# A change to a kernel

A Trainium2 kernel in Tile. Each change is traced through the code before it is run; then its result is given, and at the end why.

## The inputs

From the reference program:

~~~python
D_MODEL = 1024
BATCH = 1
SEQ = 512
DEPTH = 2
MEM_LEN = 256
MIX_WIDTH = D_MODEL
A_WIDTH = MIX_WIDTH // 2
HGRN_HEAD_DIM = 128
HGRN_HEADS = A_WIDTH // HGRN_HEAD_DIM
HGRN_CHUNK = 64
B_WIDTH = MIX_WIDTH - A_WIDTH
CONV_WIDTH = 31
C_WIDTH = MIX_WIDTH // 2
MOBA_HEAD_DIM = 64
MOBA_HEADS = C_WIDTH // MOBA_HEAD_DIM
MOBA_BLOCK = 256
MOBA_TOPK = 3
MOBA_QCHUNK = 64
D_WIDTH = MIX_WIDTH - C_WIDTH
SGU_CHUNK = 128
SGU_GROUPS = 4
SGU_GROUP_DIM = D_WIDTH // SGU_GROUPS
XA_HEADS = 4
XA_HEAD_DIM = D_MODEL // XA_HEADS
FFN_HIDDEN = ((-(-8 * D_MODEL // 3) + 255) // 256) * 256
EVEN_IN = 4 * A_WIDTH + 2 * B_WIDTH
ODD_IN = 3 * C_WIDTH + 2 * D_WIDTH
N_EVEN = (DEPTH + 1) // 2
N_ODD = DEPTH // 2
EPS = 1e-6
kernel_name = 'hybrid_hgrn2_conv_moba_sgu_trunk'
_first_inputs = setup_inputs
_narrow_inputs = setup_inputs
~~~

The reference program's inputs, by name, type and shape:

~~~text
x: float32 [1, 512, 1024]
mem: float32 [1, 256, 1024]
norm_mix: float32 [2, 1024]
norm_xattn: float32 [2, 1024]
norm_ffn: float32 [2, 1024]
mem_norm: float32 [1024]
final_norm: float32 [1024]
w_in_ab: float32 [1, 1024, 3072]
w_out_ab: float32 [1, 1024, 1024]
hgrn_lower_bounds: float32 [3, 512]
hgrn_out_norm: float32 [1, 512]
conv_dw_w: float32 [1, 31, 512]
conv_dw_b: float32 [1, 512]
conv_ln_g: float32 [1, 512]
conv_ln_b: float32 [1, 512]
w_in_cd: float32 [1, 1024, 2560]
w_out_cd: float32 [1, 1024, 1024]
sgu_ln_g: float32 [1, 512]
sgu_ln_b: float32 [1, 512]
sgu_w: float32 [1, 4, 128, 128]
sgu_b: float32 [1, 4, 128]
xa_wq: float32 [2, 1024, 1024]
xa_wkv: float32 [2, 1024, 2048]
xa_wo: float32 [2, 1024, 1024]
ffn_w_in: float32 [2, 1024, 5632]
ffn_w_out: float32 [2, 2816, 1024]
~~~

## The kernel

This version passes the check below. Parts that the changes do not touch are left out, as marked.

~~~python
from contextlib import ExitStack, nullcontext
import concourse.bass as bass
import concourse.tile as tile
from concourse import mybir
from concourse.masks import make_identity
from concourse._compat import with_exitstack
F32 = mybir.dt.float32
F32R = mybir.dt.float32r
I32 = mybir.dt.int32
AF = mybir.ActivationFunctionType
ALU = mybir.AluOpType
AX = mybir.AxisListType
P = 128
D = 1024
KT = D // P
T = 512
NT = T // P
MEM = 256
NM = MEM // P
FH = 2816
COLUMNS, _at = {}, 0
for _name, _n in (("norm_mix", 16), ("norm_xattn", 16), ("norm_ffn", 16), ("mem_norm", 8), ("final_norm", 8),
                  ("hgrn_out_norm", 4), ("conv_dw_b", 4), ("conv_ln_g", 4), ("conv_ln_b", 4), ("sgu_ln_g", 4),
                  ("sgu_ln_b", 4), ("conv_dw_w", 124)):
    COLUMNS[_name] = _at
    _at += _n
EPS = 1e-6
NEG = -3.0e38
SLOTS = 90
RAW_AHEAD = 8
SPLIT_AHEAD = 4
SPLIT_AHEAD_S = 6
SUM_AHEAD = 3
RAW_LIVE = 20
WARM = 2
POOL_CONV = 2
POOL_TAP = 1.8
DVE_TAP = 1.0
Z_LAG = 4
MOBA_S = 1.3
MOBA_T = 1.75
MOBA_LAG = 4
MOBA_AHEAD = 2
HGRN_LAG = 0
XA_Q = 1.5
XA_PV = 2.5
MOBA_O = 0.5
MOBA_PV = 3
SUM_LAG = 5.5
A_CONV = -100
A_Z = -50
A_HGRN = 100
A_MEM = -100
A_NORM = 100
class Inert:
    def __getattr__(self, name):
        return self
    def __call__(self, *args, **kwargs):
        return self
    def __getitem__(self, key):
        return self
class _Joined:
    def __init__(self, a, b):
        self.a, self.b = a, b
    def __len__(self):
        return len(self.a) + len(self.b)
    def __getitem__(self, k):
        if isinstance(k, slice):
            return (self.a + self.b)[k]
        return self.a[k] if k < len(self.a) else self.b[k - len(self.a)]
    def __iter__(self):
        return iter(self.a + self.b)
    def __contains__(self, x):
        return x in self.a or x in self.b
class Trunk:
    def __init__(self, ctx, tc, a, out, units=None):
        self.a, self.out = a, out
        self.dry = units is None
        self.units = [] if self.dry else units
        self.loads, self.raw, self.parts, self.kept = [], {}, [], {}
        self.split_at, self.load_at, self.sum_at, self.live = 0, 0, 0, 0
        self.n, self.streams, self.now, self.n_strassen = 0, [], 0.0, 0
        self.moba_done = 0
        if self.dry:
            self.nc = self.const = self.resid = self.big = self.small = Inert()
            self.psum = self.nc
            return
        self.tc, self.nc = tc, tc.nc
        pool = lambda name, bufs, **k: ctx.enter_context(tc.tile_pool(name=name, bufs=bufs, **k))
        self.const = pool("const", 1)
        self.resid = pool("resid", 1)
        self.big = pool("big", SLOTS)
        self.small = pool("small", 8)
        self.psum = pool("psum", 8, space=bass.MemoryType.PSUM)
    def uid(self, s):
        self.n += 1
        return f"{s}_{self.n}"
    def t(self, s, dt=F32):
        return self.big.tile([P, T], dt, tag="b", name=self.uid(s))
    def pair(self, s):
        return self.t(s + "h", F32R), self.t(s + "l", F32R)
    def ps(self, s):
        return self.psum.tile([P, 512], F32, tag="p", name=self.uid(s))
    def sm(self, s, n, dt=F32):
        return self.small.tile([P, n], dt, tag=f"s{n}", name=self.uid(s))
    def ahead(self, n):
        return nullcontext() if self.dry or not n else self.tc.high_priority(offset=n)
    def weave(self, stream, wait=0, ahead=0):
        self.streams.append([stream, self.now + wait, ahead])
    def tick(self, us):
        self.now += us
        for s in list(self.streams):
            if s[1] <= self.now:
                try:
                    with self.ahead(s[2]):
                        s[1] = self.now + (next(s[0]) or 0)
                except StopIteration:
                    self.streams.remove(s)
    def until(self, done):
        while not done():
            self.tick(0.5)
    def mm3(self, out, lhs, rhs, start, stop):
        seq = ((lhs[0], rhs[0]), (lhs[0], rhs[1]), (lhs[1], rhs[0]))
        for i, (w, x) in enumerate(seq):
            self.nc.tensor.matmul(out, lhsT=w, rhs=x, start=start and i == 0, stop=stop and i == 2,
                                  skip_group_check=True)
    def mm(self, out, lhs, rhs, start=True, stop=True):
        self.nc.tensor.matmul(out, lhsT=lhs, rhs=rhs, start=start, stop=stop, skip_group_check=True)
    def transpose(self, out, src):
        self.nc.tensor.transpose(out, src, self.ident)
    def his(self, *splits):
        for src, (hi, lo) in splits:
            self.nc.scalar.activation(hi, src, AF.Copy)
    def los(self, *splits):
        for src, (hi, lo) in splits:
            self.nc.vector.tensor_sub(lo, src, hi.bitcast(F32))
    def gain_his(self, *splits):
        for src, g, (hi, lo) in splits:
            self.nc.scalar.activation(hi, src, AF.Copy, scale=g)
    def gain_los(self, *splits):
        for src, g, (hi, lo) in splits:
            self.nc.vector.scalar_tensor_tensor(lo, src, g, hi.bitcast(F32), op0=ALU.mult, op1=ALU.subtract)
    def loads_of(self, i):
        item = self.units[i]
        if item[0] == "p":
            return [(i, item[1:])]
        _, unit, q, j, w, ca, cb, width = item
        names = {1: ("11",), 2: ("21",), 6: ("12", "22")}.get(q, ())
        return [((unit, n, j), (w, 2 * j + (n[0] == "2"), 1, cb if n[1] == "2" else ca, width)) for n in names]
    def load_units(self, ahead):
        while self.load_at < len(self.loads) and self.live < ahead:
            key, (w, k0, nk, c0, ncol) = self.loads[self.load_at]
            self.load_at += 1
            self.live += 1
            raw = self.t("wr")
            self.nc.sync.dma_start(raw[:, :nk * ncol].rearrange("p (k c) -> p k c", k=nk),
                                   w[k0 * P:(k0 + nk) * P, c0:c0 + ncol].rearrange("(k p) c -> p k c", p=P))
            self.raw[key] = raw
    def sums(self, i):
        item = self.units[i]
        if item[0] == "p":
            return
        _, unit, q, j, _, _, _, n = item
        nc, at = self.nc, lambda name: self.raw[unit, name, j][:, :n]
        if q in (6, 4):
            self.finish_of(self.raw[unit, "11" if q == 6 else "21", j])
        if q == 6:
            nc.vector.tensor_add(at("11"), at("11"), at("12"))
            self.raw[unit, "6", j] = self.t("w6")
            nc.vector.tensor_add(at("6"), at("11"), at("22"))
        if q == 7:
            nc.gpsimd.tensor_add(at("12"), at("12"), at("22"))
        if q == 4:
            nc.vector.tensor_add(at("21"), at("21"), at("6"))
    def sum_ahead(self, n):
        while self.sum_at < min(n, len(self.units)):
            self.load_for(self.sum_at)
            self.sums(self.sum_at)
            self.sum_at += 1
    def source(self, i):
        item = self.units[i]
        if item[0] == "p":
            self.live -= 1
            return self.raw.pop(i), item[3] * item[5]
        _, unit, q, j, _, _, _, n = item
        at = lambda name: self.raw[unit, name, j]
        if q == 6:
            return at("6"), n
        last = {5: "11", 7: "12", 4: "21", 3: "22"}.get(q)
        if last:
            self.live -= 1
            return self.raw.pop((unit, last, j)), n
        return at({1: "11", 2: "21"}[q]), n
    def first_loads(self, n):
        if not self.dry:
            if not self.loads:
                self.loads = [x for i in range(len(self.units)) for x in self.loads_of(i)]
            self.load_units(n)
    def load_for(self, i):
        while any(key not in self.raw for key, _ in self.loads_of(i)):
            self.load_units(self.live + 1)
    def split_next(self):
        item = self.units[self.split_at]
        self.load_for(self.split_at)
        self.sum_ahead(self.split_at + 1)
        raw, n = self.source(self.split_at)
        self.split_at += 1
        hi, lo = self.pair("w")
        self.his((raw[:, :n], (hi[:, :n], lo[:, :n])))
        self.parts.append([item, hi, lo, raw, n])
    def block(self, item):
        if self.dry:
            self.units.append(item)
            return self.nc, self.nc
        if not self.loads:
            self.loads = [x for i in range(len(self.units)) for x in self.loads_of(i)]
        s = item[0] == "s"
        self.load_units(RAW_LIVE if s else RAW_AHEAD)
        while not self.parts:
            self.split_next()
            self.finish_split()
        got, hi, lo, raw, n = self.parts.pop(0)
        if raw is not None:
            self.los((raw[:, :n], (hi[:, :n], lo[:, :n])))
        assert got[2 if s else 2:] == item[2:], (got, item)
        while self.split_at < len(self.units) and len(self.parts) < (SPLIT_AHEAD_S if s else SPLIT_AHEAD):
            self.split_next()
        if s and self.units[min(self.split_at + SUM_AHEAD, len(self.units) - 1)][0] == "s":
            self.sum_ahead(self.split_at + SUM_AHEAD)
        self.load_units(RAW_LIVE if s else RAW_AHEAD)
        return hi, lo
    def finish_of(self, raw):
        for part in self.parts:
            item, hi, lo, r, n = part
            if r is raw:
                self.los((r[:, :n], (hi[:, :n], lo[:, :n])))
                part[3] = None
    def unit(self, w, k0, nk, c0, ncol):
        hi, lo = self.block(("p", w, k0, nk, c0, ncol))
        shape = lambda x: x if self.dry else x[:, :nk * ncol].rearrange("p (k c) -> p k c", k=nk)
        return shape(hi), shape(lo)
    def finish_split(self):
        for part in self.parts:
            item, hi, lo, raw, n = part
            if raw is not None:
                self.los((raw[:, :n], (hi[:, :n], lo[:, :n])))
                part[3] = None
                return
    def proj_t(self, w, c0, acts, n=T, k0=0, order=None, accs=None, stop=True, size=2):
        begin = accs is None
        if begin:
            accs = [self.ps("pt") for _ in range(2)]
        groups = []
        for k in order or range(len(acts)):
            if groups and len(groups[-1]) < size and groups[-1][-1] == k - 1:
                groups[-1].append(k)
            else:
                groups.append([k])
        for gi, g in enumerate(groups):
            hi, lo = self.unit(w, k0 + g[0], len(g), c0, 256)
            for m in range(2):
                for i, k in enumerate(g):
                    s = slice(m * P, (m + 1) * P)
                    self.mm3(accs[m][:, :n], (hi[:, i, s], lo[:, i, s]), acts[k],
                             start=begin and gi == 0 and i == 0,
                             stop=stop and gi == len(groups) - 1 and i == len(g) - 1)
                    self.finish_split()
                    self.tick(3 * n / 2400)
        return accs
    def proj_tok(self, w, c0, acts, nt=NT):
        accs = [self.ps("pk") for _ in range(nt)]
        for k, (xh, xl) in enumerate(acts):
            hi, lo = self.unit(w, k, 1, c0, 512)
            for t in range(nt):
                s = slice(t * P, (t + 1) * P)
                self.mm3(accs[t], (xh[:, s], xl[:, s]), (hi[:, 0], lo[:, 0]), start=k == 0, stop=k == len(acts) - 1)
                self.finish_split()
                self.tick(0.65)
        return accs
# ... lines 280 to 296 left out
            for p in range(2):
                done(q, p, banks[home, p])
    def constants(self):
        nc, a, c = self.nc, self.a, self.const
        self.zeros = self.t("zeros")
        nc.vector.memset(self.zeros, 0.0)
        self.ident = c.tile([P, P], F32, name="ident")
        if not self.dry:
            make_identity(nc, self.ident)
        def ones(name, v, n):
            o = c.tile([P, n], F32, name=name)
            nc.vector.memset(o, v)
            return o
        self.o1024 = ones("o1024", 1.0 / 1024, 1)
        self.o512 = ones("o512", 1.0 / 512, P)
        self.o128 = ones("o128", 1.0 / 128, 1)
        self.mhalf = ones("mhalf", -0.5, 4)
        cols = a["columns"]
        self.cols = c.tile([P, cols.shape[1]], F32, name="cols")
        nc.scalar.dma_start(self.cols, cols)
        self.cw = self.cols[:, COLUMNS["conv_dw_w"]:]
    def vcol(self, name, k):
        i = COLUMNS[name] + k
        return self.cols[:, i:i + 1]
    def masks(self):
        g, c = self.nc.gpsimd, self.const
        self.tri = c.tile([P, 4, P], F32, name="tri")
        g.memset(self.tri, 1.0)
        g.affine_select(out=self.tri, in_=self.tri, compare_op=ALU.is_ge, fill=0.0, base=0,
                        pattern=[[0, 4], [1, P]], channel_multiplier=-1)
        g.memset(self.tri[0:64, :, 64:128], 0.0)
        self.rev = c.tile([P, P], F32, name="rev")
        g.memset(self.rev, 1.0)
        g.affine_select(out=self.rev, in_=self.rev, compare_op=ALU.is_ge, fill=0.0, base=-1,
                        pattern=[[-1, P]], channel_multiplier=1)
        g.memset(self.rev[64:128, 0:64], 0.0)
        self.causal = c.tile([P, T], F32, name="causal")
        g.memset(self.causal, 0.0)
        g.affine_select(out=self.causal, in_=self.causal, compare_op=ALU.is_ge, fill=NEG, base=T - P,
                        pattern=[[-1, T]], channel_multiplier=1)
    def lower_bound(self):
        nc = self.nc
        hb = [self.t("hb") for _ in range(3)]
        for i in range(3):
            nc.sync.dma_start(hb[i], self.a["hgrn_lower_bounds"][0 + i].partition_broadcast(P))
        m = self.t("hm")
        yield 12
        nc.vector.tensor_max(m, hb[0], hb[1])
        nc.vector.tensor_max(m, m, hb[2])
        for i in range(3):
            nc.vector.tensor_sub(hb[i], hb[i], m)
        yield 3
        for i in range(3):
            nc.scalar.activation(hb[i], hb[i], AF.Exp)
        yield 3
        nc.vector.tensor_add(m, hb[0], hb[1])
        nc.vector.tensor_add(m, m, hb[2])
        yield 1
        for i in range(4):
            s = slice(i * P, (i + 1) * P)
            nc.vector.reciprocal(m[:, s], m[:, s])
            yield 1
        nc.vector.tensor_mul(hb[0], hb[0], m)
        nc.vector.tensor_scalar(hb[1], hb[0], -1.0, 1.0, op0=ALU.mult, op1=ALU.add)
        self.lb, self.oml = hb[0], hb[1]
    def tok_rstd(self, ms, n, s):
        e, r = self.sm(s + "e", 4), self.sm(s + "r", 4)
        self.nc.vector.tensor_scalar(e[:, :n], ms, EPS, None, op0=ALU.add)
        self.nc.gpsimd.tensor_tensor(r[:, :n], e[:, :n], self.mhalf[:, :n], op=ALU.pow)
        return r
    def spread(self, r, n=NT):
        ps = self.ps("spread")
        for t in range(n):
            self.transpose(ps[:, t * P:(t + 1) * P], r[:, t:t + 1].to_broadcast([P, P]))
        return ps
    def colsum_tok(self, srcs, ones, n=NT):
        ps = self.ps("cst")
        for i, src in enumerate(srcs):
            for t in range(n):
                self.mm(ps[:, t:t + 1], src[:, t * P:(t + 1) * P], ones[:, :1], start=i == 0 and t == 0,
                        stop=i == len(srcs) - 1)
        return ps
    def square(self, k):
        nc = self.nc
        if self.ssum is None:
            self.ssum = self.t("ssum")
            nc.scalar.activation(self.ssum, self.x[k], AF.Square)
        else:
            sq = self.t("sq")
            nc.scalar.activation(sq, self.x[k], AF.Square)
            nc.gpsimd.tensor_add(self.ssum, self.ssum, sq)
    def new_x(self):
        self.xg, self.ssum = [None] * KT, None
        self.xc = [None] * 4
    def x_norm(self, every=True):
        self.r = self.rb = None
        yield SUM_LAG
        r = self.tok_rstd(self.colsum_tok([self.ssum], self.o1024)[:, :NT], NT, "xn")
        if every:
            yield 2
            ps = self.spread(r)
            rb = self.t("rb")
            self.nc.vector.tensor_copy(rb, ps)
            self.rb = rb
        self.r = r
    def load_x(self):
        nc = self.nc
        self.xpair = [self.resid.tile([P, 2, T], F32, name=f"x{k}", tag=f"x{k}") for k in range(KT // 2)]
# ... lines 405 to 415 left out
        for k in range(0, KT, 2):
            parts = []
            for i in (k, k + 1):
                self.xg[i] = self.pair("xg")
                parts.append((self.x[i], self.vcol("norm_mix", i), self.xg[i]))
            self.gain_his(*parts)
            self.gain_los(*parts)
        def squares():
            for k in range(KT):
                self.square(k)
                yield 1.2
            self.weave(self.x_norm(), 2.5, A_NORM)
# ... lines 428 to 430 left out
    def out_proj(self, w, acts, g, order=None, k0=0, partial=False, late=None):
# ... lines 432 to 435 left out
        def done(mp, accs):
# ... lines 437 to 445 left out
            elif g is not None:
                parts = []
                for k in pairs:
                    self.xg[k] = self.pair("xg")
                    parts.append((self.x[k], self.vcol(g[0], g[1] * KT + k), self.xg[k]))
                self.gain_his(*parts)
# ... lines 452 to 470 left out
    def combine(self, mp, g):
        nc = self.nc
        a, b = slice(0, T // 2), slice(T // 2, T)
        g0, g1, c = self.t("g0"), self.t("g1"), self.t("c56")
        for i, f in enumerate((g0, g1)):
            k = 2 * mp + i
            nc.scalar.activation(f, self.x[k], AF.Copy, scale=self.vcol(g[0], g[1] * KT + k))
        if mp % 2 == 0:
            self.c3 = self.t("c3"), self.pair("a3")
        c3, p3 = self.c3
        h = b if mp % 2 else a
        nc.vector.tensor_sub(c[:, a], g0[:, b], g1[:, b])
        nc.vector.tensor_sub(g0[:, b], g0[:, a], g0[:, b])
        nc.gpsimd.tensor_sub(c[:, b], c[:, a], g0[:, a])
        nc.gpsimd.tensor_add(c3[:, h], g1[:, a], c[:, b])
        pairs = [self.pair("xc") for _ in range(3)]
        splits = list(zip((g0, g1, c), pairs)) + [(c3[:, h], tuple(x[:, h] for x in p3))]
        self.his(*splits)
        self.los(*splits)
        part = lambda pr, s: tuple(x[:, s] for x in pr)
        self.xc[mp] = {1: part(pairs[0], a), 7: part(pairs[0], b), 2: part(pairs[1], a), 4: part(pairs[1], b),
                       5: part(pairs[2], a), 6: part(pairs[2], b), 3: part(p3, h)}
    def mem_prep(self):
        nc = self.nc
        self.mem = None
        mt = [self.t("mem") for _ in range(KT // 2)]
        halves = [slice(i * MEM, (i + 1) * MEM) for i in range(2)]
        for kp in range(KT // 2):
            nc.scalar.dma_start(mt[kp].rearrange("p (k m) -> p k m", k=2),
                                self.a["mem"][2 * kp * P:(2 * kp + 2) * P, :].rearrange("(k p) m -> p k m", p=P))
        yield 6
        sqs = [self.t("msq") for _ in range(KT // 2)]
        for kp in range(KT // 2):
            nc.scalar.activation(sqs[kp], mt[kp], AF.Square)
            if kp:
                nc.gpsimd.tensor_add(sqs[0], sqs[0], sqs[kp])
            yield 1
        acts = []
        for kp in range(KT // 2):
            hi, lo = self.pair("mg")
            parts = [(mt[kp][:, s], self.vcol("mem_norm", 2 * kp + i), (hi[:, s], lo[:, s]))
                     for i, s in enumerate(halves)]
            self.gain_his(*parts)
            yield 1
            self.gain_los(*parts)
            acts += [p[2] for p in parts]
            yield 1
        r = self.tok_rstd(self.colsum_tok([sqs[0][:, s] for s in halves], self.o1024, NM)[:, :NM], NM, "mr")
        yield 4
        rm = self.const.tile([P, NM], F32, name="rm")
        nc.vector.tensor_copy(rm, r[:, :NM])
        rmb = self.const.tile([P, MEM], F32, name="rmb")
        nc.vector.tensor_copy(rmb, self.spread(rm, NM)[:, :MEM])
        self.mem, self.mem_r = acts, (rm, rmb)
    def mem_again(self):
        nc = self.nc
        self.mem = None
        halves = [slice(i * MEM, (i + 1) * MEM) for i in range(2)]
        acts = []
        for kp in range(KT // 2):
            mt = self.t("mem")
            nc.scalar.dma_start(mt.rearrange("p (k m) -> p k m", k=2),
                                self.a["mem"][2 * kp * P:(2 * kp + 2) * P, :].rearrange("(k p) m -> p k m", p=P))
            yield 4
            hi, lo = self.pair("mg")
            parts = [(mt[:, s], self.vcol("mem_norm", 2 * kp + i), (hi[:, s], lo[:, s]))
                     for i, s in enumerate(halves)]
            self.gain_his(*parts)
            yield 1
            self.gain_los(*parts)
            acts += [p[2] for p in parts]
            yield 1
        self.mem = acts
    def mem_kv(self, l):
        nc = self.nc
        w = self.a["xa_wkv"][l]
        self.until(lambda: self.mem is not None)
        acts, (rm, rmb) = self.mem, self.mem_r
        kT = []
        for hp in range(KT // 2):
            accs = self.proj_t(w, hp * 256, acts, n=MEM)
            hi, lo = self.pair("kT")
            f = self.t("kf")
            ss = [slice(i * MEM, (i + 1) * MEM) for i in range(2)]
            for i in range(2):
                nc.vector.tensor_mul(f[:, ss[i]], accs[i][:, :MEM], rmb)
            self.his((f, (hi, lo)))
            self.los((f, (hi, lo)))
            kT += [(hi[:, s], lo[:, s]) for s in ss]
        v = [[None] * 2 for _ in range(NM)]
        for half in range(2):
            accs = self.proj_tok(w, D + half * 512, acts, nt=NM)
            parts = []
            for t in range(NM):
                v[t][half] = self.pair("vx")
                parts.append((accs[t], rm[:, t:t + 1], v[t][half]))
            self.gain_his(*parts)
            self.gain_los(*parts)
        self.kv = kT, v
    def cross_head(self, h, q, rs, nrs, o):
        nc = self.nc
        kT, v = self.kv
        halves = [slice(i * MEM, (i + 1) * MEM) for i in range(2)]
        ps = []
        def norm(p, su):
            ri = self.sm("ri", 2)
            nc.vector.reciprocal(ri, su)
            for i, s in enumerate(halves):
                nc.gpsimd.tensor_scalar(p[:, s], p[:, s], ri[:, i:i + 1], 1.0, op0=ALU.mult, op1=ALU.mult)
            ps.append(p)
        for tp in range(NT // 2):
            sc = self.ps("sc")
            for i in range(2):
                ts = slice((2 * tp + i) * P, (2 * tp + i + 1) * P)
                for k in range(2):
                    self.mm3(sc[:, halves[i]], (q[k][0][:, ts], q[k][1][:, ts]), kT[2 * h + k],
                             start=k == 0, stop=k == 1)
            mx, nb, su = (self.sm(s, 2) for s in ("mx", "nb", "su"))
            nc.vector.reduce_max(mx, sc.rearrange("p (a b) -> p a b", a=2), axis=AX.X)
            nc.vector.tensor_mul(nb, mx, nrs[:, 2 * tp:2 * tp + 2])
            p = self.t("p")
            for i, s in enumerate(halves):
                nc.scalar.activation(p[:, s], sc[:, s], AF.Exp, bias=nb[:, i:i + 1],
                                     scale=rs[:, 2 * tp + i:2 * tp + i + 1], accum_out=su[:, i:i + 1])
            yield 1.3
            norm(p, su)
        yield 1.5
        pt = [self.ps("pt") for _ in range(NM)]
        for tp in range(NT // 2):
            for i in range(2):
                for m in range(NM):
                    t = 2 * tp + i
                    self.transpose(pt[m][:, t * P:(t + 1) * P], ps[tp][:, i * MEM + m * P:i * MEM + (m + 1) * P])
            if tp == 0:
                yield 0.5
        pT = [self.pair("pT") for _ in range(NM)]
        splits = [(pt[m], pT[m]) for m in range(NM)]
        self.his(*splits)
# ... lines 609 to 612 left out
        for e in range(2):
            c = h * 256 + e * P
            half, cs = c // 512, slice(c % 512, c % 512 + P)
            for m in range(NM):
                self.mm3(ac[e], (v[m][half][0][:, cs], v[m][half][1][:, cs]), pT[m], start=m == 0, stop=m == NM - 1)
            if e == 0:
                yield 0
        out = [self.pair("o") for _ in range(2)]
        splits = [(ac[e], out[e]) for e in range(2)]
        self.his(*splits)
# ... lines 623 to 625 left out
    def cross(self, l):
# ... lines 627 to 630 left out
        for h in range(4):
            accs = self.proj_t(wq, h * 256, self.xg)
            q = [self.pair("q") for _ in range(2)]
            splits = [(accs[i], q[i]) for i in range(2)]
            self.his(*splits)
# ... lines 636 to 643 left out
    def ffn_unit(self, w, c, width, h):
        nc = self.nc
        xc, n = self.xc, width
        late, held = [], {}
        def done(q, p, bank):
            late.append((q, p, bank))
            if q != 1:
                self.until(lambda: self.r is not None)
            if self.r is not None:
                flush()
        def flush():
            for q, p, bank in late:
                evict(q, p, bank[:, :n])
            late.clear()
        def evict(q, p, bank):
# ... lines 659 to 672 left out
            elif q == 4:
                s = self.t("fs")[:, :n]
                nc.vector.scalar_tensor_tensor(s, bank, r2, held[7, p], op0=ALU.mult, op1=ALU.add)
                nc.scalar.activation(s, s, AF.Silu)
                nc.gpsimd.tensor_mul(h[p + 2], h[p + 2], s)
            else:
                h[p] = self.t("fh")[:, :n]
                nc.vector.scalar_tensor_tensor(h[p], bank, r1, held[6, p], op0=ALU.mult, op1=ALU.subtract)
                nc.gpsimd.tensor_mul(h[p], h[p], held[2, p])
        self.strassen(w, c, FH + c, width, xc, done)
    def hidden(self, h, nk, out):
        for k in range(nk):
            ps = self.ps("ht")
            for t in range(NT):
                self.transpose(ps[:, t * P:(t + 1) * P], h[t][:, k * P:(k + 1) * P])
            pr = self.pair("h")
            self.his((ps, pr))
            yield 1
            self.los((ps, pr))
            out[k] = pr
            yield 1.5
# ... lines 694 to 710 left out
    def conv(self, i, c, out):
# ... lines 712 to 716 left out
        for s in range(1, 31):
            if i < POOL_CONV:
                m = self.t("cm")
                nc.scalar.activation(m[:, s:], c[:, :T - s], AF.Copy, scale=wk(30 - s))
                nc.gpsimd.tensor_add(o[:, s:], o[:, s:], m[:, s:])
            else:
                nc.vector.scalar_tensor_tensor(o[:, s:], c[:, :T - s], wk(30 - s), o[:, s:],
# ... lines 724 to 728 left out
    def convs(self, c, out, which):
        for i in which:
            while c[i] is None:
                yield 0
            yield from self.conv(i, c[i], out)
    def conv_norm(self, cv, o):
# ... lines 735 to 749 left out
        for i in range(4):
            sqs.append(self.t("csq"))
            nc.scalar.activation(sqs[i], cv[i], AF.Square)
            if i:
                nc.gpsimd.tensor_add(sqs[0], sqs[0], sqs[i])
        yield 6
        r = self.tok_rstd(self.colsum_tok(sqs[:1], self.o512)[:, :NT], NT, "cn")
# ... lines 757 to 760 left out
        for i in range(4):
            nc.vector.tensor_mul(cv[i], cv[i], rb)
            splits.append((cv[i], self.pair("ob")))
        yield 1
        for i in range(4):
# ... lines 766 to 769 left out
        for i in range(4):
            self.los(splits[i])
            o[4 + i] = splits[i][1]
            yield 0
    def hgrn_head(self, h, q, sg, lnf, kf, kd, v, out):
        nc = self.nc
        hs = slice(h * P, (h + 1) * P)
        am = self.t("am")
        nc.gpsimd.memset(am, 0.0)
        cum = self.ps("cum")
        for t in range(NT):
# ... lines 781 to 789 left out
        at = [banks[n % 2][:, (n // 2) * P:(n // 2 + 1) * P] for n in range(7)]
        for n in range(7):
            half = slice(64 * (n % 2), 64 * (n % 2) + 64)
            self.mm(at[n], kd[n // 2][half, hs], v[n // 2][half, hs])
        nc.vector.tensor_mul(en, kfT, en)
        nc.vector.tensor_mul(q, q, ep)
# ... lines 796 to 828 left out
        nc.vector.tensor_mul(o, o, ps)
        pr = self.pair("oa")
        self.his((o, pr))
        yield 1
        self.los((o, pr))
        out[h] = pr
    def mixer0(self):
# ... lines 836 to 841 left out
        for cp in range(2):
            bb = self.proj_t(w, 2560 + cp * 256, xg, size=2)
            if cp == 0:
                aa = self.proj_t(w, 2048, xg)
                self.until(lambda: self.rb is not None)
                self.weave(self.mem_prep(), 0, A_MEM)
            s = [self.t("gb") for _ in range(2)]
            for i in range(2):
                nc.vector.tensor_mul(s[i], bb[i], self.rb)
                nc.scalar.activation(s[i], s[i], AF.Sigmoid)
            if cp:
                aa = self.proj_t(w, 2048 + cp * 256, xg)
            for i in range(2):
                c = self.t("c")
                nc.vector.tensor_mul(c, aa[i], self.rb)
                nc.vector.tensor_mul(c, c, s[i])
                cv[2 * cp + i] = c
        ff = self.proj_tok(w, 512, xg)
        kf = [self.t("f") for _ in range(NT)]
        for t in range(NT):
            nc.scalar.activation(kf[t], ff[t], AF.Sigmoid, scale=self.r[:, t:t + 1])
        lnf, kd, v = [], [], []
        def gates():
            for t in range(NT):
                nc.vector.tensor_mul(kf[t], kf[t], self.oml)
                nc.vector.tensor_add(kf[t], kf[t], self.lb)
                yield 1
            for t in range(NT):
                lnf.append(self.t("lnf"))
                nc.scalar.activation(lnf[t], kf[t], AF.Ln)
            yield 2.6
            for t in range(NT):
                nc.vector.tensor_scalar(kf[t], kf[t], -1.0, 1.0, op0=ALU.mult, op1=ALU.add)
            for t in range(NT):
                ps = self.ps("rev")
                self.mm(ps, self.rev, lnf[t])
                k = self.t("kd")
                nc.scalar.activation(k, ps, AF.Exp)
                yield 1.3
                nc.vector.tensor_mul(k, k, kf[t])
                kd.append(k)
        self.until(lambda: self.lb is not None)
        self.weave(gates(), 1)
        ii = self.proj_tok(w, 1024, xg)
        for t in range(NT):
            vt = self.t("v")
            nc.scalar.activation(vt, ii[t], AF.Copy, scale=self.r[:, t:t + 1])
            v.append(vt)
        o = [None] * KT
        for hp in range(2):
            gg = self.proj_t(w, 1536 + hp * 256, xg)
            sg, q = [], []
            for i in range(2):
                g = self.t("sg")
                nc.vector.tensor_mul(g, gg[i], self.rb)
                nc.scalar.activation(g, g, AF.Silu)
                sg.append(g)
            qq = self.proj_t(w, hp * 256, xg)
            for i in range(2):
                g = self.t("hq")
                nc.vector.tensor_mul(g, qq[i], self.rb)
                nc.scalar.activation(g, g, AF.Silu)
                q.append(g)
            self.until(lambda: len(kd) == NT)
            for i in range(2):
                self.weave(self.hgrn_head(2 * hp + i, q[i], sg[i], lnf, kf, kd, v, o), HGRN_LAG * i, A_HGRN)
        self.weave(self.conv_norm(cvo, o))
        self.mem_kv(0)
        self.until(lambda: None not in o[:4])
        self.out_proj(self.a["w_out_ab"][0], o, ("norm_xattn", 0), late=4)
    def moba_scores(self, q, k, rs, nrs, p):
        nc = self.nc
        def norm(pt, n, su):
            ri = self.sm("mri", 1)
            nc.vector.reciprocal(ri, su)
            nc.gpsimd.tensor_scalar(pt[:, :n], pt[:, :n], ri, 1.0, op0=ALU.mult, op1=ALU.mult)
        for h in range(8):
            while q[h // 2] is None or h - self.moba_done > MOBA_AHEAD:
# ... lines 920 to 924 left out
            for t in range(NT):
# ... lines 926 to 931 left out
                mx, nb, su = (self.sm(s, 1) for s in ("mmx", "mnb", "msu"))
                nc.vector.tensor_tensor_reduce(out=ps[:, :n], in0=ps[:, :n], in1=self.causal[:, T - n:], op0=ALU.add,
                                               op1=ALU.max, scale=1.0, scalar=NEG, accum_out=mx)
                nc.vector.tensor_mul(nb, mx, nrs[:, t:t + 1])
                pt = self.t("mp")
# ... lines 937 to 941 left out
    def moba(self, p, v, o):
# ... lines 943 to 945 left out
        for h in range(8):
# ... lines 947 to 956 left out
            for b, js in enumerate(((0,), (1, 3), (2,))):
# ... lines 958 to 964 left out
                self.los(*splits)
                hi, lo = self.pair("mpT")
                splits = [(ps[:, :n], (hi[:, :n], lo[:, :n]))]
                self.his(*splits)
# ... lines 969 to 982 left out
            if e == 0:
                f = self.t("mo")
            g, sides = self.t("mg"), (slice(0, 64), slice(64, 128))
            nc.scalar.copy(g[sides[e]], ac[sides[1 - e]])
            yield MOBA_O
            nc.vector.tensor_add(f[sides[e]], ac[sides[e]], g[sides[e]])
            if e:
                pr = self.pair("oc")
                self.his((f, pr))
                yield 1
                self.los((f, pr))
                o[h // 2] = pr
    def stack_v(self, v, half):
        vz = self.t("vz", F32R)
        both = vz.rearrange("p (h i d) -> p h i d", h=4, i=2)
        fs = v[:, half * 256:(half + 1) * 256].rearrange("p (h d) -> p h d", h=4)
        self.nc.scalar.activation(both[:, :, 0], fs, AF.Copy)
        self.nc.vector.tensor_sub(both[:, :, 1], fs, both[:, :, 0].bitcast(F32))
        return vz
    def sgu_constants(self):
        nc, a = self.nc, self.a
        self.sgu = None
        sbb, ws, ones = self.t("sbb"), self.t("ws"), self.t("ones")
        nc.gpsimd.dma_start(sbb, a["sgu_b"][0].rearrange("g t -> (g t)").partition_broadcast(P))
        g4 = ws.rearrange("p (g s) -> p g s", g=4)
        nc.gpsimd.dma_start(g4, a["sgu_w"])
        nc.gpsimd.memset(ones, 1.0)
        nc.gpsimd.affine_select(out=g4, in_=g4, compare_op=ALU.is_ge, fill=0.0, base=0,
                                pattern=[[0, 4], [1, P]], channel_multiplier=-1)
        yield 10
        ps = self.ps("sws")
        self.mm(ps, ones[:, :P], ws)
        yield 1
        for g in range(4):
            s = slice(g * P, (g + 1) * P)
            nc.vector.scalar_tensor_tensor(sbb[:, s], ps[:, s], self.vcol("sgu_ln_b", g), sbb[:, s],
                                           op0=ALU.mult, op1=ALU.add)
        self.sgu = ws, sbb
    def mixer1(self):
        nc, a = self.nc, self.a
        w = a["w_in_cd"][0]
        xg = self.xg
        self.weave(self.sgu_constants())
        self.weave(self.mem_again(), 20)
        q, k = [None] * 4, [None] * 4
        o = [None] * KT
        sides = slice(0, 64), slice(64, 128)
        def keys(pp):
            kk = self.proj_t(w, 512 + pp * 256, xg)
            self.until(lambda: self.rb is not None)
            for i in range(2):
                f = self.t("mk")
                nc.vector.tensor_mul(f, kk[i], self.rb)
                both, lo = [self.t("mkh", F32R) for _ in range(2)], self.t("mkl", F32R)
                for e, s in enumerate(sides):
                    self.his((f[s], (both[e][s], None)))
                    self.los((f[s], (both[e][s], lo[s])))
                for e, s in enumerate(sides):
                    self.his((f[s], (both[e][sides[1 - e]], None)))
                k[2 * pp + i] = both, lo
        def queries(pp):
            qq = self.proj_t(w, pp * 256, xg)
            for i in range(2):
                both = [self.t("mq", F32R) for _ in range(2)]
                splits = [(qq[i][s], (both[e][s], both[e][sides[1 - e]])) for e, s in enumerate(sides)]
                self.his(*splits)
                self.los(*splits)
                q[2 * pp + i] = both
        self.weave(self.x_norm(), 0, A_NORM)
        keys(0)
        rs, nrs = self.sm("mrs", 4), self.sm("mnrs", 4)
        nc.vector.tensor_scalar(rs, self.r, 0.125, None, op0=ALU.mult)
        nc.vector.tensor_scalar(nrs, self.r, -0.125, None, op0=ALU.mult)
        vv = self.proj_tok(w, 1024, xg)
        v = []
        for t in range(NT):
            f = self.t("mv")
            nc.scalar.activation(f, vv[t], AF.Copy, scale=self.r[:, t:t + 1])
            v.append(f)
# ... lines 1062 to 1082 left out
        def znorm():
            for t in range(NT):
# ... lines 1085 to 1090 left out
                nc.vector.tensor_scalar(e, mv.rearrange("p (g b) -> p g b", b=2)[:, :, 1], EPS, None, op0=ALU.add)
                nc.gpsimd.tensor_tensor(rz, e, self.mhalf, op=ALU.pow)
                yield 1.5
                for g in range(4):
# ... lines 1095 to 1099 left out
        def gates():
            for g in range(4):
                while not ready:
                    yield 0.5
                ws, sbb = self.sgu
                ps = self.ps("mix")
                for t in range(NT):
                    self.mm(ps[:, t * P:(t + 1) * P], zn[t][:, g * P:(g + 1) * P], ws[:, g * P:(g + 1) * P])
                yield 1
                m = self.t("m")
                nc.vector.scalar_tensor_tensor(
                    m.rearrange("p (a b) -> p a b", a=4), ps.rearrange("p (a b) -> p a b", a=4),
                    self.vcol("sgu_ln_g", g), sbb[:, None, g * P:(g + 1) * P].to_broadcast([P, 4, P]),
                    op0=ALU.mult, op1=ALU.add)
                nc.gpsimd.tensor_mul(m, m, us[g])
                pr = self.pair("od")
                self.his((m, pr))
                yield 1
# ... lines 1118 to 1124 left out
    def finish(self):
        nc = self.nc
        w, mp, acts, k0 = self.tail
        units = []
        def half(ts):
            accs = []
            for m in range(2):
                s = slice(m * P, (m + 1) * P)
                accs.append(self.ps("pt"))
                for u, k in enumerate(range(0, len(acts), 2)):
                    if u == len(units):
                        units.append(self.unit(w, k0 + k, min(2, len(acts) - k), mp * 256, 256))
                    hi, lo = units[u]
                    for i, (xh, xl) in enumerate(acts[k:k + 2]):
# ... lines 1139 to 1143 left out
        def norm(ts, accs):
# ... lines 1145 to 1156 left out
            for kp in (3, 0, 1, 2):
                for k in (2 * kp, 2 * kp + 1):
# ... lines 1159 to 1162 left out
                    elif kp < 2 and k % 2:
                        nc.gpsimd.tensor_mul(x, x, rb[:, :256])
                    else:
                        nc.vector.tensor_mul(x, x, ps[:, :256])
                nc.sync.dma_start(self.out[2 * kp * P:(2 * kp + 2) * P, ts].rearrange("(k p) t -> p k t", p=P),
                                  self.xpair[kp][:, :, ts])
        for h in range(2):
            ts = slice(h * 256, (h + 1) * 256)
            self.weave(norm(ts, half(ts)))
        self.until(lambda: not self.streams)
    def run(self):
        self.lb = None
        self.load_x()
        self.mixer0()
        self.cross(0)
        self.ffn(0)
        self.mixer1()
        self.cross(1)
        self.ffn(1)
        self.finish()
@with_exitstack
def trunk_kernel(ctx: ExitStack, tc: tile.TileContext, a, out):
    plan = Trunk(ctx, tc, a, out)
    plan.run()
    real = Trunk(ctx, tc, a, out, plan.units)
    with tc.manual_schedule(engines={tc.nc.tensor.engine}):
        real.run()
_INS = ['hgrn_lower_bounds', 'w_in_ab', 'w_out_ab', 'w_in_cd', 'w_out_cd', 'sgu_b',
        'xa_wq', 'xa_wkv', 'xa_wo', 'ffn_w_in', 'ffn_w_out']
def lay_out(inputs):
    import numpy as np
    arrays = {name: np.ascontiguousarray(inputs[name]) for name in _INS}
    arrays["x"] = np.ascontiguousarray(np.asarray(inputs["x"])[0].T)
    arrays["mem"] = np.ascontiguousarray(np.asarray(inputs["mem"])[0].T)
    arrays["columns"] = np.ascontiguousarray(
        np.concatenate([np.asarray(inputs[name]).reshape(-1, P) for name in COLUMNS]).T)
    arrays["sgu_w"] = np.ascontiguousarray(np.asarray(inputs["sgu_w"])[0].transpose(2, 0, 1))
    return arrays
def lay_back(out):
    import numpy as np
    return np.ascontiguousarray(out.T)[None]
def kernel(**inputs):
    import concourse.bacc as _bacc
    import concourse.tile as _tile
    from concourse import mybir as _mybir
    from concourse.bass_utils import run_bass_kernel_spmd as _run
    nc = _bacc.Bacc("TRN2", target_bir_lowering=False, num_devices=1)
    arrays, args = {}, {}
    for name, a in lay_out(inputs).items():
        arrays[f"in_{name}_dram"] = a
        args[name] = nc.dram_tensor(f"in_{name}_dram", a.shape, _mybir.dt.from_np(a.dtype), kind="ExternalInput").ap()
    out = nc.dram_tensor("out_0_dram", (D, T), _mybir.dt.float32, kind="ExternalOutput").ap()
# ... lines 1215 to 1219 left out
~~~

## The check

Each version is built for the chip and then run in the instruction-level simulator with its race detector on. The run must end, and the outputs must be finite and agree with the reference within bounds. A version can fail by a data race, a semaphore race, a deadlock, NaN or inf, wrong values, a read of memory that it has not written, or a refusal by the build. The simulator fills memory that was never written with NaN and refuses most reads of bytes that still belong to an earlier tile. Tile gives a tile its slot at its first write; tiles of one tag take their slots in the order in which the code first writes them, while other ready work may be reordered; a deadlock over slots is found when the kernel is built.

## Change 1, to the kernel above

~~~diff
--- before.py
+++ after.py
@@ -26,7 +26,9 @@
     _at += _n
 EPS = 1e-6
 NEG = -3.0e38
-SLOTS = 90
+SLOTS = 56
+RAW_SLOTS = 24
+SPLIT_SLOTS = 10
 RAW_AHEAD = 8
 SPLIT_AHEAD = 4
 SPLIT_AHEAD_S = 6
@@ -82,7 +84,7 @@
         self.n, self.streams, self.now, self.n_strassen = 0, [], 0.0, 0
         self.moba_done = 0
         if self.dry:
-            self.nc = self.const = self.resid = self.big = self.small = Inert()
+            self.nc = self.const = self.resid = self.big = self.wraw = self.wsplit = self.small = Inert()
             self.psum = self.nc
             return
         self.tc, self.nc = tc, tc.nc
@@ -90,6 +92,8 @@
         self.const = pool("const", 1)
         self.resid = pool("resid", 1)
         self.big = pool("big", SLOTS)
+        self.wraw = pool("wraw", RAW_SLOTS)
+        self.wsplit = pool("wsplit", SPLIT_SLOTS)
         self.small = pool("small", 8)
         self.psum = pool("psum", 8, space=bass.MemoryType.PSUM)
     def uid(self, s):
@@ -99,6 +103,8 @@
         return self.big.tile([P, T], dt, tag="b", name=self.uid(s))
     def pair(self, s):
         return self.t(s + "h", F32R), self.t(s + "l", F32R)
+    def w(self, s, dt=F32):
+        return self.wraw.tile([P, T], dt, tag="wr", name=self.uid(s))
     def ps(self, s):
         return self.psum.tile([P, 512], F32, tag="p", name=self.uid(s))
     def sm(self, s, n, dt=F32):
@@ -152,7 +158,7 @@
             key, (w, k0, nk, c0, ncol) = self.loads[self.load_at]
             self.load_at += 1
             self.live += 1
-            raw = self.t("wr")
+            raw = self.w("wr")
             self.nc.sync.dma_start(raw[:, :nk * ncol].rearrange("p (k c) -> p k c", k=nk),
                                    w[k0 * P:(k0 + nk) * P, c0:c0 + ncol].rearrange("(k p) c -> p k c", p=P))
             self.raw[key] = raw
@@ -166,7 +172,7 @@
             self.finish_of(self.raw[unit, "11" if q == 6 else "21", j])
         if q == 6:
             nc.vector.tensor_add(at("11"), at("11"), at("12"))
-            self.raw[unit, "6", j] = self.t("w6")
+            self.raw[unit, "6", j] = self.w("w6")
             nc.vector.tensor_add(at("6"), at("11"), at("22"))
         if q == 7:
             nc.gpsimd.tensor_add(at("12"), at("12"), at("22"))
@@ -205,7 +211,7 @@
         self.sum_ahead(self.split_at + 1)
         raw, n = self.source(self.split_at)
         self.split_at += 1
-        hi, lo = self.pair("w")
+        hi, lo = [self.wsplit.tile([P, T], F32R, tag="ws", name=self.uid("w" + x)) for x in "hl"]
         self.his((raw[:, :n], (hi[:, :n], lo[:, :n])))
         self.parts.append([item, hi, lo, raw, n])
     def block(self, item):
@@ -549,7 +555,7 @@
         kT = []
         for hp in range(KT // 2):
             accs = self.proj_t(w, hp * 256, acts, n=MEM)
-            hi, lo = self.pair("kT")
+            hi, lo = [self.w("kT" + x, F32R) for x in "hl"]
             f = self.t("kf")
             ss = [slice(i * MEM, (i + 1) * MEM) for i in range(2)]
             for i in range(2):
@@ -562,7 +568,7 @@
             accs = self.proj_tok(w, D + half * 512, acts, nt=NM)
             parts = []
             for t in range(NM):
-                v[t][half] = self.pair("vx")
+                v[t][half] = [self.w("vx" + x, F32R) for x in "hl"]
                 parts.append((accs[t], rm[:, t:t + 1], v[t][half]))
             self.gain_his(*parts)
             self.gain_los(*parts)
~~~

### Trace

**1. The diff, hunk by hunk.**
- Constants: `SLOTS` goes 90 → 56; new `RAW_SLOTS = 24`, `SPLIT_SLOTS = 10`.
- Dry init: `wraw` and `wsplit` also become `Inert()`.
- Real init: two new SBUF pools of 24 and 10 buffers.
- New method `w`: a `[P, T]` tile, tag `wr`, from `wraw`.
- `load_units`: `raw` moves to `wr`.
- `sums`: the `w6` tile moves to `wr`.
- `split_next`: hi and lo move to tag `ws` in `wsplit`.
- `mem_kv`: `kT` and `vx` pairs move to `wr`.
- Every other `t()` and `pair()` stays on tag `b`, now with 56 slots.

**2. Space and names.** A slot is 512 × 4 = 2048 bytes per partition. 56 + 24 + 10 = 90, so the total is unchanged and the allocator sees no growth. In the dry pass, `self.w` goes through `self.wraw.tile`, which is `Inert`; the listcomp over `"hl"` yields two items, so unpacking works. `v[t][half]` becomes a list, indexed as `[0]` and `[1]` and unpacked by `for src, g, (hi, lo)`. The local `w` in `load_units` and `mem_kv` does not hide the attribute `self.w`. No operand changes dtype, memory or engine. Closed.

**3. Does `wsplit` with 10 slots stall on `SPLIT_AHEAD_S = 6`?** Seven units (one current, six ahead) would want 14 slots. Hand run at entry to a strassen run: the p units before it leave unit k and k+1..k+3 with hi and lo written; then come hi of k+4..k+6. That is 2 + 6 + 3 = 11 slots, one more than the 10. Hi k+6 waits for the matmuls of unit k, whose hi and lo were written earlier. For p units: 4 ahead plus the current is 5 × 2 = 10. `finish_split` walks `parts` in order, so an older lo is not placed behind a long run of newer ones. The wait is for older PE work only. This costs overlap, not progress, in the printed part.

**4. `finish` and `wsplit`.** `units.append(self.unit(...))` keeps all units of the tail through both halves, since `hi, lo = units[u]` is used again by the second `half`. With `len(acts)` of 8 that is 4 units, 8 slots; above 10 acts it would exceed 10 slots. `self.tail` is set in unshown lines, so the length is unknown. Left open.

**5. `wraw` in the strassen phase.** Per unit there are 4 `j` × (11, 21, 12, 22) = 16 raws, plus 4 `w6` tiles that `live` does not count. `RAW_LIVE = 20` lets four raws of the next unit in: 20 + 4 = 24. That fits exactly. Popped raws still awaiting `los` add transient holders, but their `los` need only `ws` slots, which step 3 frees. The order of q is in unshown lines (`strassen`).

**6. `wraw` in `mem_kv` and `cross`.** `kT` holds 4 × 2 = 8 and `vx` holds 2 × 2 × 2 = 8, so 16 stay until the heads have read them. With `RAW_AHEAD = 8` live raws the sum is 24. Raws popped but not yet subtracted drain through `ws` without needing a later `wr` tile. The margin is nil, but no printed cycle appears.

**7. Does tag `b` fit in 56?** Previously raws, splits and kv shared the 90 with the activations, and at a time without kv (mixer0 before `mem_kv`) the activations could take all that the weights left: about 8 to 12 raws and 10 splits, leaving around 68 to 72. Now the ceiling is 56. Count mixer0 while `gg` and `qq` of `hp = 1` run, when `hgrn_head` 0 and 1 are woven in:
- `xg`: 8 pairs = 16, still read by `qq` of `hp = 1`.
- `kf`, `lnf`, `kd`, `v`: 4 × 4 = 16, passed to every head, so held for heads 2 and 3.
- `sg`, `hq` of `hp = 0`: 4; `sg` of `hp = 1`: 2.
- `mg` from `mem_prep`, woven at `cp == 0`: 4 pairs = 8, held until `mem_kv(0)`, which comes after.
- conv outputs: 4, held until `conv_norm`, woven after this loop; the conv inputs `c` still being tapped add up to a few more.
- `rb`: 1; `zeros`: 1 if it still has later readers (not printed).
Sum: 16 + 16 + 6 + 8 + 4 + 1 = 51, with 1 or 2 `c` and `zeros` about 53 to 54.

**8. What the heads add.** Each head writes `am`, then uses `en`, `ep`, `kfT` and later `o` and a pair; some of those allocations are in unshown lines of `hgrn_head`. `am`, `en`, `ep` and one more tile from the unshown lines, taken together, are four; with `HGRN_LAG * i` = 0 both heads run together, so up to 8 more. 54 + 8 = 62 > 56.

**9. Can the wait resolve?** The kernel runs under `manual_schedule(engines={tc.nc.tensor.engine})`, so the PE keeps code order. The heads' matmuls and transposes are emitted from `tick` inside the `proj_t` loops for `gg` and `qq`. A head's PE instruction whose operand (`en`) has no slot blocks the PE. The slots that could free are `xg`, held for later `qq` matmuls behind it on the same PE queue; `kf`/`lnf`/`kd`/`v`, held for heads 2 and 3; `mg`, held for `mem_kv`. All sit later in PE order. Finishing convolutions free a `c` without the PE, worth one or two slots. That forms a cycle: operand waits for slot, slot waits for PE, PE waits for operand.

**10. A second place, mixer1.** `xg` 16, `mq` 4 × 2 = 8, `mk` 4 × 3 = 12, `mem_again` `mg` 8, `ws` and `sbb` 2, `rb` 1 make 47. `mv` 4, or up to 8 `vz` from `stack_v`, raise it to 51 to 55, before `mp` tiles (four per head, running ahead by `MOBA_AHEAD`), `mpT` pairs, `o` pairs, `us` and `zn`. Some `mq`/`mk` free as heads finish, but the U/Z projections that read `xg` are woven with moba PE work. The margin is again negative or nil.

**11. Other fault classes.** Tile still orders every access by its tile, so the move adds no race. No new read precedes its write: `w6` is written by `tensor_add` before `source` returns it, `kT` by `his`/`los` and `vx` by `gain_his`/`gain_los`. No value changes.

**12. Weighing.** Arithmetic, space and operands are unchanged; all risk is in slots. The strongest finding is steps 7 to 9: 56 activation slots against a demand near 60 held across in-order PE work. Steps 5 and 6 have zero margin, and step 4 is open. The forecast is a slot deadlock found when the kernel is built.

Verdict before the run: it deadlocks (chance of passing: 10 in 100).

### Result

The version deadlocked.

~~~text
DeadlockException: Deadlock detected!
Tile wh_2070_8337 (needed by I-8339, InstActivation from kernel.py::139) is waiting for a slot of tag 'ws' of pool 'wsplit' (bufs=10); all of that tag's slots are held by wh_1999_8110, wh_2014_8162, wh_2026_8202, wh_2044_8253, wh_2057_8291, wl_2000_8111, wl_2015_8163, wl_2027_8203, wl_2045_8254, wl_2058_8292.
Tile mpTl_2037_8232 (needed by I-8262, InstTensorTensor from kernel.py::142) is waiting for a slot of tag 'b' of pool 'big' (bufs=56); all of that tag's slots are held by mgh_1840_7586, mgh_1858_7655, mgh_1870_7714, mgh_1898_7810, mgl_1841_7587, mgl_1859_7656, mgl_1871_7715, mgl_1899_7811, mkh_1927_7899, mkh_1928_7900, mkh_1931_7910, mkh_1932_7911, mkl_1929_7901, mkl_1933_7912, mo_2009_8147, mpTh_2024_8196, mpTh_2036_8231, mpTl_2025_8197, mp_1974_8036, mp_1986_8071, mp_1992_8094, mp_2007_8136, mp_2022_8185, mp_2034_8222, mp_2043_8251, mq_1993_8096, mq_1994_8097, mq_1995_8102, mq_1996_8103, mv_ [cut]
If the tiles on a line above must be live at the same time, raise bufs= for their tag or give some of them another tag.
  line 1221, in kernel: with _tile.TileContext(nc) as tc:
~~~

## Trying a fix

Step 10 found it: mpTl_2037_8232 lacks a slot of tag b among 56, whose holders include eight mg tiles of mem_again; that list is cut. The ws line, with all 10 held, follows from the stalled PE. Repair: fewer early mg and mp tiles, because the 90 slots are divided.

~~~diff
--- before.py
+++ after.py
@@ -43,5 +43,5 @@
 MOBA_T = 1.75
 MOBA_LAG = 4
-MOBA_AHEAD = 2
+MOBA_AHEAD = 1
 HGRN_LAG = 0
 XA_Q = 1.5
@@ -551,4 +551,7 @@
         nc = self.nc
         w = self.a["xa_wkv"][l]
+        if l:
+            self.mem = None
+            self.weave(self.mem_again())
         self.until(lambda: self.mem is not None)
         acts, (rm, rmb) = self.mem, self.mem_r
@@ -1030,5 +1033,4 @@
         xg = self.xg
         self.weave(self.sgu_constants())
-        self.weave(self.mem_again(), 20)
         q, k = [None] * 4, [None] * 4
         o = [None] * KT
~~~

Starting mem_again in mem_kv, likely after the projections that read xg, removes eight tiles from the crowded stretch; MOBA_AHEAD = 1 caps mp at two heads, four fewer tiles. Clearing self.mem first prevents use of layer 0's tiles. Pools and total stay at 90. The hidden us, zn and stack_v counts may still exceed 56, and the tail in finish with 10 ws slots remains open. Success is somewhat likelier than not. Chance of passing: 60 in 100.

The patched version passed the check.

The pass, without a run on a chip, confirms that the later start of `mem_again` and `MOBA_AHEAD = 1` together cure the shortage; neither was tested alone. The call of `mem_kv` for layer 1 is in left-out lines, so the point at which `mem_again` now starts is not shown. Given up: `mem_again`'s early start and one head of score lookahead. "four fewer tiles" guesses at left-out `moba_done` code and concerns the ceiling: the stop showed seven mp tiles, under two heads' eight. The "open" tail in `finish` fits 10 slots. The PE stall is likely, not shown.

## Why change 1 failed

The deciding rule comes from the message: a tile waits until its own tag has a free slot, so room idle in one tag cannot serve another. Before the change one tag of 90 slots held weights, splits and activations together, so activations could take whatever the weights left free. The split removed that reserve while the prefetch for the later `mem_kv` kept its early start.

On a chip. The build stops while the instructions are being ordered, so no program exists and nothing reaches a chip.

The trace in hindsight. Steps 7 to 9 decided it, with the right shortage, of tag `b`, in the wrong place: the reported holders are mixer1's. Step 10 named that place, and its `mem_again` "`mg` 8" is confirmed.

Step 8, "54 + 8 = 62 > 56", and step 9, "That forms a cycle", are false for mixer0: scheduling went on to mixer1, and the patched version passes with the same 56. Step 8 guessed at left-out `hgrn_head` allocations.

Step 3, "This costs overlap, not progress", holds: the patched version keeps the 10 `ws` slots and passes.

Step 10's "`mq` 4 × 2 = 8, `mk` 4 × 3 = 12" is false for the moment of the stop: the list shows 4 and 6.

The pass closes step 4: the tail in `finish` fits. Steps 5 and 6 leaned on left-out lines; their 24 slots proved enough.

To carry over. When one shared tile tag is divided into several with the same total, count each tag's simultaneous holders at every phase, above all tiles prefetched for a later phase (here `mem_again`'s `mg`), against that tag's own slots, and ask whether the work that frees a slot can run before the tile that waits for it is written.
